# A change to a kernel

A Trainium2 kernel in Tile. Each change is traced through the code before it is run; then its result is given, and at the end why.

## The inputs

From the reference program:

~~~python
D_MODEL = 1024
BATCH = 1
SEQ = 512
DEPTH = 2
GRID_W = 64
CTX_LEN = 256
HEAD_DIM = 64
ATTN_W = D_MODEL // 2
N_Q_HEADS = ATTN_W // HEAD_DIM
N_KV_HEADS = max(1, N_Q_HEADS // 4)
GQA_GROUP = N_Q_HEADS // N_KV_HEADS
KV_W = N_KV_HEADS * HEAD_DIM
ROPE_AXIS_DIM = HEAD_DIM // 2
ROPE_THETA = 10000.0
Q_BLOCK = 128
FOURIER_W = D_MODEL // 4
FOURIER_GROUPS = 4
FOURIER_GROUP_DIM = FOURIER_W // FOURIER_GROUPS
HYENA_W = D_MODEL - ATTN_W - FOURIER_W
HYENA_BANDS = 16
HYENA_EMB = 1 + 2 * HYENA_BANDS
HYENA_FILTER_W = 64
HYENA_FAST_DECAY = 0.3
HYENA_SLOW_DECAY = 1.5
HYENA_TARGET = 1e-2
MIX_W = ATTN_W + FOURIER_W + HYENA_W
Q0 = 0
K0 = ATTN_W
V0 = K0 + KV_W
F0 = V0 + KV_W
H0 = F0 + FOURIER_W
IN_W = H0 + 3 * HYENA_W
D_FF = int(math.ceil(8 * D_MODEL / 3 / 128)) * 128
NORM_EPS = 1e-6
kernel_name = 'hybrid_attn_fourier_hyena_dit'
~~~

The reference program's inputs, by name, type and shape:

~~~text
x: float32 [1, 512, 1024]
c: float32 [1, 1024]
ctx: float32 [1, 256, 1024]
c_ctx: float32 [1024]
w_mod: float32 [2, 1024, 6144]
b_mod: float32 [2, 6144]
g_pre_mix: float32 [2, 1024]
g_post_mix: float32 [2, 1024]
g_pre_ffn: float32 [2, 1024]
g_post_ffn: float32 [2, 1024]
w_in: float32 [2, 1024, 1792]
g_q: float32 [2, 64]
g_k: float32 [2, 64]
w_fourier: float32 [2, 256, 256]
w_hy_conv: float32 [2, 3, 768]
b_hy_conv: float32 [2, 768]
hy_w1: float32 [2, 33, 64]
hy_b1: float32 [2, 64]
hy_fr1: float32 [2, 64]
hy_w2: float32 [2, 64, 64]
hy_b2: float32 [2, 64]
hy_fr2: float32 [2, 64]
hy_w3: float32 [2, 64, 512]
hy_bias: float32 [2, 256]
w_out: float32 [2, 1024, 1024]
w_up: float32 [2, 1024, 5632]
w_ffn_conv: float32 [2, 3, 5632]
b_ffn_conv: float32 [2, 5632]
w_down: float32 [2, 2816, 1024]
~~~

## The kernel

This version passes the check below. Parts that the changes do not touch are left out, as marked.

~~~python
import math
import concourse.bass as bass
import concourse.tile as tile
from concourse import mybir
from concourse.masks import make_identity
F32 = mybir.dt.float32
F32R = mybir.dt.float32r
I32 = mybir.dt.int32
AF = mybir.ActivationFunctionType
ALU = mybir.AluOpType
AX = mybir.AxisListType
PSUM = bass.MemoryType.PSUM
DRAM = bass.MemoryType.DRAM
P = 128
D = 1024
KD = 8
L = 512
C = 256
HD = 64
NH = 8
NKV = 2
DFF = 2816
MF = DFF // P
EPS = 1e-6
TWO_PI = 2.0 * math.pi
ROUND = 12582912.0
# ... lines 27 to 29 left out
PI_LO = 3.1415925
V_BMOD, V_GPM, V_GPF, V_FCW, V_FCB, V_HCW, V_HCB, V_HB = 0, 48, 56, 64, 196, 240, 258, 264
V_N = 266
class Stream:
    def __init__(self, name, T, idx):
        self.name, self.T, self.NT, self.idx = name, T, T // P, idx
def f32(ap):
    return ap.bitcast(F32)
C512, C256, CTR, CF512 = 0.216, 0.109, 0.109, 0.86
BUFS = {"M": 27, "T": 6, "L": 8, "Wr": 3, "Wh": 4, "Wl": 4, "Wm": 2}
class Net:
    def __init__(self, tc, I, out, pools):
        self.tc, self.nc, self.I, self.out = tc, tc.nc, I, out
        self.sb, self.psw, self.psn, self.dr = pools
        self.n = 0
        self.now = 0.0
        self.fillers = []
        self.X = Stream("x", L, 0)
        self.Cx = Stream("c", C, 1)
    def phase(self, s):
        pass
    def add(self, name, gen, lane="mod"):
        self.fillers.append([gen, self.now, name, lane])
    def step(self, f):
        self.phase(f[2])
        try:
            c, w = next(f[0])
        except StopIteration:
            self.fillers.remove(f)
            return
        self.now += c
        f[1] = self.now + w
    def ready(self, skip=None):
        lanes = {skip}
        for f in self.fillers:
            if f[3] not in lanes and f[1] <= self.now:
                return f
            lanes.add(f[3])
    def pump(self, g, skip=None):
        end = self.now + g
        while self.now < end:
            f = self.ready(skip)
            if f is None:
                heads = {}
                for f in self.fillers:
                    heads.setdefault(f[3], f[1])
                nxt = [v for k, v in heads.items() if k != skip]
                if not nxt or min(nxt) >= end:
                    self.now = end
                    return
                self.now = min(nxt)
                continue
            self.step(f)
    def need(self, name):
        lane = [f[3] for f in self.fillers if f[2] == name]
        while any(f[2] == name for f in self.fillers):
            f = next(f for f in self.fillers if f[3] == lane[0])
            self.pump(f[1] - self.now, lane[0])
            self.step(f)
    def go(self, name, gen, bg=0.0):
        self.phase(name)
        owed = 0.0
        for c, w in gen:
            self.now += c
            if w > 0:
                self.pump(w)
            owed += c * bg
            while owed > 0:
                f = self.ready()
                if f is None:
                    break
                t = self.now
                self.step(f)
                owed -= max(self.now - t, 0.05)
                self.now = t
            owed = min(owed, 1.0)
            self.phase(name)
    def nm(self, s):
        self.n += 1
        return f"{s}{self.n}"
    def tl(self, shape, dt, tag, s=None):
        return self.sb.tile(shape, dt, tag=tag, name=self.nm(s or tag), bufs=BUFS.get(tag, 1))
    def M(self, s, dt=F32R):
        return self.tl([P, 1024], dt, "M", s)
    def T(self, cols, s="t", dt=F32, parts=P):
        return self.tl([P, 512], dt, "T", s)[:parts, :cols]
    def small(self, s, cols, bufs=4, tag=None):
        return self.sb.tile([P, cols], F32, tag=tag or s, bufs=bufs, name=self.nm(s))
    def pw(self):
        return self.psw.tile([P, 1024], F32, tag="w", name=self.nm("pw"))
    def pn(self):
        return self.psn.tile([P, 512], F32, tag="n", name=self.nm("pn"))
    def split(self, hi, lo, src, el=None):
        nc = self.nc
        nc.scalar.copy(hi, src)
        (el or nc.vector).tensor_tensor(lo, src, f32(hi), op=ALU.subtract)
    def load_w(self, src, shape=None):
        shape = shape or [P, 1024]
        r = self.tl(shape, F32, "Wr")
        self.nc.sync.dma_start(r, src)
        h, lo = self.tl(shape, F32R, "Wh"), self.tl(shape, F32R, "Wl")
        self.split(h, lo, r)
        return h, lo
    def mm3(self, ps, l, r, first, last):
        nc = self.nc
        nc.tensor.matmul(ps, l[0], r[0], start=first, stop=False)
        nc.tensor.matmul(ps, l[0], r[1], start=False, stop=False)
        nc.tensor.matmul(ps, l[1], r[0], start=False, stop=last)
    def rsqrt(self, v, scale, eps):
        nc = self.nc
        n = v.shape[1]
        b = 4 if n == 1 else 1
        x, h, y, t = (self.small(f"rs_{c}", n, 2 * b if c == "y" else b, tag=f"rs_{c}{n}") for c in "xhyt")
        nc.vector.tensor_scalar(x, v, scale, eps, op0=ALU.mult, op1=ALU.add)
        nc.vector.tensor_scalar(h, x, -0.5, None, op0=ALU.mult)
        nc.vector.tensor_scalar(y.bitcast(I32), x.bitcast(I32), 1, None, op0=ALU.logical_shift_right)
        nc.vector.tensor_scalar(y.bitcast(I32), y.bitcast(I32), -1.0, float(0x5F3759DF), op0=ALU.mult, op1=ALU.add)
        for _ in range(3):
            nc.vector.tensor_tensor(t, y, y, op=ALU.mult)
            nc.vector.tensor_tensor(t, t, h, op=ALU.mult)
            nc.vector.scalar_tensor_tensor(y, t, 1.5, y, op0=ALU.add, op1=ALU.mult)
        return y
    def sumsq_half(self, s, src, h):
        v = src[:, h * 512 : (h + 1) * 512]
        self.nc.vector.tensor_tensor_reduce(out=self.T(512, "junk"), in0=v, in1=v, scale=1.0, scalar=0.0, op0=ALU.mult, op1=ALU.add, accum_out=s[:, h : h + 1])
    def rstd_of(self, s):
        self.nc.vector.tensor_tensor(s[:, 0:1], s[:, 0:1], s[:, 1:2], op=ALU.add)
        return self.rsqrt(s[:, 0:1], 1.0 / D, EPS)
    def row_rstd(self, src):
        s = self.small("ss", 2, 6)
        for h in range(2):
            self.sumsq_half(s, src, h)
        return self.rstd_of(s)
    def consts(self):
        nc, I = self.nc, self.I
        t = lambda n, shape: self.sb.tile(shape, F32, tag=n, bufs=1, name=n)
        self.ident = t("ident", [P, P])
        make_identity(nc, self.ident)
        cv = t("cv", [P, KD, 2])
        nc.sync.dma_start(cv, I["cvec"])
        self.cpad = t("cpad", [P, KD, 32])
        nc.vector.memset(self.cpad, 0.0)
        nc.scalar.activation(self.cpad[:, :, 0:2], cv, AF.Silu)
        self.vec = []
        for l in range(2):
            v = t(f"vec{l}", [P, V_N])
            nc.sync.dma_start(v, I["vec"][l])
            self.vec.append(v)
        self.sel = t("sel", [P, 2, P])
        nc.sync.dma_start(self.sel, I["sel"])
        self.bd = t("bd", [P, 2, P])
        nc.sync.dma_start(self.bd, I["bd"])
        self.ones = t("ones", [P, P])
        nc.vector.memset(self.ones, 1.0)
    def mod_block(self, l, b, out, tag="Wm"):
        nc, I = self.nc, self.I
        ps = self.pn()
        for q in range(4):
            w = self.tl([P, 2, 512], F32, tag, "wm")
            nc.sync.dma_start(w, I["w_mod"][l, b, q])
            for k in range(2):
                j = 2 * q + k
                g = j % 4
                nc.tensor.matmul(ps[32 * g : 32 * g + 32, :], self.cpad[:, j, :], w[:, k, :], start=j < 4, stop=j >= 4, skip_group_check=True)
            if q < 3:
                yield 0.44, 1.2
        s = self.T(512, "mods")
        nc.scalar.copy(s, ps)
        out.append(s)
        yield 0.44, 1.0
    def mod_chan(self, l, which, out, tag="Wm"):
        nc = self.nc
        vec = self.vec[l]
        A = self.small("modA", 16, 2).rearrange("p (k s) -> p k s", s=2)
        B = self.small("modB", 16, 2).rearrange("p (k s) -> p k s", s=2)
        for dst, off in ((B, 0), (A, 1)):
            blk = which * 6 + off * 2
            for h in range(2):
                o = []
                yield from self.mod_block(l, blk + h, o, tag)
                pt = self.pn()
                for c in range(4):
                    nc.tensor.transpose(pt[:, c * P : (c + 1) * P], o[0][:, c * P : (c + 1) * P], self.ident)
                view = pt.rearrange("p (c g r) -> p c r g", c=4, g=4)[:, :, 0:2, :]
                nc.vector.tensor_reduce(dst[:, 4 * h : 4 * h + 4, :], view, axis=AX.X, op=ALU.add)
                yield 0.44, 0.0
            bias = vec[:, V_BMOD + which * 24 + off * 8 : V_BMOD + which * 24 + off * 8 + 8]
            nc.vector.tensor_tensor(dst, dst, bias.unsqueeze(2).broadcast_to([P, 8, 2]), op=ALU.add)
        g = vec[:, (V_GPF if which else V_GPM) :][:, 0:8].unsqueeze(2).broadcast_to([P, 8, 2])
        nc.vector.scalar_tensor_tensor(A, A, 1.0, g, op0=ALU.add, op1=ALU.mult)
        out[l, which] = (A, B)
    def mod_gate(self, l, which, streams):
        nc, I = self.nc, self.I
        G = [self.M("G", F32) for _ in streams]
        for h in range(2):
            o = []
            yield from self.mod_block(l, which * 6 + 4 + h, o)
            bb = [self.T(512, "bb") for _ in range(2)]
            for e in range(2):
                nc.gpsimd.dma_start(bb[e], I["rows"][l, which * 2 + e, h].partition_broadcast(P))
            for st, g in zip(streams, G):
                ps = self.pn()
                nc.tensor.matmul(ps, self.sel[:, st.idx, :], o[0], start=True, stop=True)
                gh = g[:, h * 512 : (h + 1) * 512]
                nc.vector.tensor_tensor(gh, ps, bb[0], op=ALU.add)
                nc.gpsimd.tensor_tensor(gh, gh, bb[1], op=ALU.mult)
                yield CF512, 0.0
        for st, g in zip(streams, G):
            st.G[which] = g
    def norm_rows(self, st, xt, ss=None):
        st.xn = []
        for t in range(st.NT):
            r = self.rstd_of(ss[t]) if ss else self.row_rstd(xt[t])
            n = self.M("xn", F32)
            self.nc.scalar.activation(n, xt[t], AF.Copy, scale=r)
            st.xn.append(n)
    def norm_cols(self, st, AB):
        nc = self.nc
        T, NT = st.T, st.NT
        A, B = AB
        st.h = []
        kp = 512 // T
        tl = None
        for k in range(KD):
            ps = self.pn()
            for t in range(NT):
                nc.tensor.transpose(ps[:, t * P : (t + 1) * P], st.xn[t][:, k * P : (k + 1) * P], self.ident)
            tf = self.T(512, "tf")
            a, b = A[:, k, st.idx : st.idx + 1], B[:, k, st.idx : st.idx + 1]
            if k % 2 == 0:
                nc.vector.tensor_scalar(tf[:, :T], ps[:, :T], a, b, op0=ALU.mult, op1=ALU.add)
            else:
                nc.scalar.activation(tf[:, :T], ps[:, :T], AF.Identity, scale=a, bias=b)
            if k % kp == 0:
                tl = self.M("h").rearrange("p (k e t) -> p k e t", k=kp, e=2)
            hi, lo = tl[:, k % kp, 0, :], tl[:, k % kp, 1, :]
            self.split(hi, lo, tf[:, :T], nc.gpsimd if k % 3 == 2 else None)
            st.h.append((hi, lo))
            yield NT * CTR, 0.6
    def proj_acc(self, st, name, l, h, tok_ap, ncol=512):
        acc = [self.pw() for _ in range((st.NT + 1) // 2)]
        for q in range(4):
            hi, lo = self.load_w(self.I[name][l, h, q], [P, 2, 512])
            for t in range(st.NT):
                ps = acc[t // 2][:, (t % 2) * 512 : (t % 2) * 512 + ncol]
                for kk in range(2):
                    k = 2 * q + kk
                    lh = tuple(tok_ap(st, a, t) for a in st.h[k])
                    self.mm3(ps, lh, (hi[:, kk, :ncol], lo[:, kk, :ncol]), k == 0, k == KD - 1)
                yield 6 * ncol * C512 / 512, 0.0
        self.acc = [acc[t // 2][:, (t % 2) * 512 : (t % 2) * 512 + ncol] for t in range(st.NT)]
    def nat(self, st, a, t):
        return a[:, t * P : (t + 1) * P]
    def par(self, st, a, t):
        half = st.NT // 2
        par, i = t // half, t % half
        return a[:, i * 256 + par : i * 256 + 256 : 2]
    def load_gains(self, l):
        nc, I = self.nc, self.I
        gq = self.tl([P, 4, HD], F32, "gq")
        nc.sync.dma_start(gq, I["gqk"][l].partition_broadcast(P))
        nc.vector.tensor_scalar(gq[:, 0:2], gq[:, 0:2], HD**-0.5, None, op0=ALU.mult)
        self.gq = gq
    def rope_tables(self):
        nc, I = self.nc, self.I
        self.tabs = []
        for e in range(2):
            rc = self.tl([P, 2, 4, HD], F32, "L", "rc")
            nc.gpsimd.dma_start(rc, I["rope"][e])
            tab = self.sb.tile([P, 2, 4, HD], F32, tag="rtab", bufs=2, name=self.nm("rtab"))
            for s in range(2):
                nc.gpsimd.tensor_tensor(tab[:, s], rc[:, s], self.gq[:, 2 * e + s, :].unsqueeze(1).broadcast_to([P, 4, HD]), op=ALU.mult)
            self.tabs.append(tab)
# ... lines 303 to 321 left out
    def head_sumsq(self, dst, ps, n):
        nc = self.nc
        sq = self.T(n, "sq")
        nc.scalar.activation(sq, ps, AF.Square)
        nc.vector.tensor_reduce(dst, sq.rearrange("p (h d) -> p h d", d=HD), axis=AX.X, op=ALU.add)
    def proj_q(self, l, st):
        nc = self.nc
        yield from self.proj_acc(st, "w_in_t", l, 0, self.nat)
        qraw = [self.M("qraw", F32).rearrange("p (t h d) -> p t h d", t=2, d=HD) for _ in range(st.NT // 2)]
        qss = self.small("qss", st.NT * NH, 1, tag=f"qss{st.name}")
        for t in range(st.NT):
            nc.scalar.copy(qraw[t // 2][:, t % 2], self.acc[t].rearrange("p (h d) -> p h d", d=HD))
            self.head_sumsq(qss[:, t * NH : (t + 1) * NH], self.acc[t], 512)
        self.add("q" + st.name, self.post_q(st, qraw, qss), "qk")
# ... lines 336 to 339 left out
        st.Q = [self.M("Q").rearrange("p (h t) -> p h t", t=st.T) for _ in range(NH // hp)]
# ... lines 341 to 358 left out
    def alloc_kv(self):
        self.KD_ = [self.M("KDup")[:, :768] for _ in range(NKV)]
        self.KL_ = self.M("KLo")[:, :768]
        self.V_ = [self.M("V")[:, :768].rearrange("p (t c) -> p t c", c=P) for _ in range(NKV)]
# ... lines 363 to 381 left out
    def post_k(self, st, kraw, kss, kt0):
# ... lines 383 to 385 left out
        for t in range(st.NT):
            o = self.head_norm_rope(kraw[:, t], NKV, rstd[:, t * NKV : (t + 1) * NKV], 1, t, st is self.X)
            ks = self.sb.tile([P, NKV, 2, HD], F32R, tag="ks", bufs=2, name=self.nm("ks"))
# ... lines 389 to 400 left out
    def conv3(self, dst, ps, w0, w1, w2, b):
        nc = self.nc
        T = dst.shape[1]
        nc.scalar.activation(dst, ps, AF.Identity, scale=w1, bias=b)
        nc.vector.scalar_tensor_tensor(dst[:, 1:T], ps[:, 0 : T - 1], w0, dst[:, 1:T], op0=ALU.mult, op1=ALU.add)
        nc.vector.scalar_tensor_tensor(dst[:, 0 : T - 1], ps[:, 1:T], w2, dst[:, 0 : T - 1], op0=ALU.mult, op1=ALU.add)
    def proj_hyena(self, l, st):
        nc = self.nc
        vec = self.vec[l]
        n = 2 if st is self.X else 4
        tl = [self.M("uc", F32).rearrange("p (m t) -> p m t", m=n) for _ in range(4 // n)]
        ap = [t[:, m, :] for t in tl for m in range(n)]
        st.x0, st.u = ap[0:2], ap[2:4]
        for m in (2, 4, 3, 5, 0, 1):
            w = self.load_w(self.I["w_in_c"][l, m], [P, KD, P])
            ps = self.pw()[:, : st.T]
            for k in range(KD):
                self.mm3(ps, (w[0][:, k, :], w[1][:, k, :]), st.h[k], k == 0, k == KD - 1)
                if k % 2 and k < KD - 1:
                    yield 6 * C512 * st.T / 512, 0.0
            cw = [vec[:, V_HCW + 6 * j + m : V_HCW + 6 * j + m + 1] for j in range(3)]
            dst = self.T(st.T, "v") if m >= 4 else (st.x0 + st.u)[m]
            self.conv3(dst, ps, *cw, vec[:, V_HCB + m : V_HCB + m + 1])
            if m >= 4:
                nc.gpsimd.tensor_tensor(st.u[m - 4], st.u[m - 4], dst, op=ALU.mult)
            yield 6 * C512 * st.T / 512, 0.0
    def sine(self, ps, b, fr, T):
        nc = self.nc
        a = self.T(T, "sa", parts=64)
        n = self.T(T, "sn", parts=64)
        nc.vector.tensor_scalar(a, ps, b, fr, op0=ALU.add, op1=ALU.mult)
        nc.vector.tensor_scalar(n, a, 1.0 / TWO_PI, ROUND, op0=ALU.mult, op1=ALU.add)
        nc.vector.tensor_scalar(n, n, -ROUND, None, op0=ALU.add)
        for c in (CW1, CW2, CW3):
            nc.vector.scalar_tensor_tensor(a, n, -c, a, op0=ALU.mult, op1=ALU.add)
        nc.vector.tensor_scalar(a, a, PI_LO, -PI_LO, op0=ALU.min, op1=ALU.max)
        nc.scalar.activation(a, a, AF.Sin)
        return a
    def dft(self, key, st, ft, n):
        r = []
        for which in range(n):
            if key == "hdft":
                t = self.tl([P, 2, st.NT // 2, P], F32R, "L", "dft")
            else:
                t = self.tl([P, 2, st.T // 2], F32R, "L", "dft")
            self.nc.gpsimd.dma_start(t, self.I[f"{key}_{st.name}"][which, ft])
            r.append((t[:, 0], t[:, 1]))
        return r
    def half2(self, s):
        return self.T(512, s).rearrange("p (s d) -> p s d", s=2)
    def filter(self, l, st, keep):
        nc, I = self.nc, self.I
        half = st.NT // 2
        hw = self.tl([64, 132], F32, "hw")
        nc.gpsimd.dma_start(hw, I["hyw"][l])
        w3 = self.tl([64, 512], F32, "L", "hw3")
        nc.gpsimd.dma_start(w3, I["hyw3"][l])
        w1, w2 = hw[0:33, 4:68], hw[:, 68:132]
        zT = self.T(st.T, "zT", parts=33)
        nc.gpsimd.dma_start(zT, I["zT_" + st.name])
        src, w = zT, w1
        for j in range(2):
            ps = self.pn()
            nc.tensor.matmul(ps[0:64, : st.T], w, src, start=True, stop=True)
            src = self.sine(ps[0:64, : st.T], hw[:, j : j + 1], hw[:, 2 + j : 3 + j], st.T)
            w = w2
            yield CF512 * st.T / 512, 6.0
        sd = []
        acc = self.T(512, "facc")
        for t in range(st.NT):
            par, i = t // half, t % half
            ps = self.pn()
            s0 = i * 256 + par
            nc.tensor.matmul(ps, src[:, s0 : s0 + 255 : 2], w3, start=True, stop=True)
            dec = self.T(512, "dec")
            nc.gpsimd.dma_start(dec, I["decay_" + st.name][t])
            nc.vector.tensor_tensor(dec, ps, dec, op=ALU.mult)
            ab = acc if t == 0 else self.T(512, "fab")
            nc.vector.scalar_tensor_tensor(ab, dec, -1.0, dec, op0=ALU.mult, op1=ALU.max)
            if t:
                nc.gpsimd.tensor_tensor(acc, acc, ab, op=ALU.add)
            f = self.half2("fsd")
            nc.gpsimd.tensor_tensor(f[:, 0, :], dec[:, 0:256], dec[:, 256:512], op=ALU.add)
            nc.gpsimd.tensor_tensor(f[:, 1, :], dec[:, 0:256], dec[:, 256:512], op=ALU.subtract)
            q = self.M("sd").rearrange("p (e s d) -> p e s d", e=2, s=2)
            self.split(q[:, 0], q[:, 1], f)
            sd.append(q)
            yield CF512, 2.0
        ps = self.pn()
        for e in range(2):
            nc.tensor.matmul(ps[:, 0:256], self.ones, acc[:, e * 256 : (e + 1) * 256], start=e == 0, stop=e == 1)
        inv = self.T(256, "finv")
        nc.vector.reciprocal(inv, ps[:, 0:256])
        nc.vector.tensor_scalar(inv, inv, 1.0 / st.T, None, op0=ALU.mult)
        ivb = inv.unsqueeze(1).broadcast_to([P, 2, 256])
        yield CF512, 3.0
        nf = st.NT // 2
        K = []
        for ft in range(nf):
            Kt = self.M("K", F32).rearrange("p (s q d) -> p s q d", s=2, q=2)
            pe, po = self.pn(), self.pn()
            mats = self.dft("hdft", st, ft, 4)
            yield from self.dft_fwd(st, pe, po, mats, lambda t, s: (sd[t][:, 0, s, :], sd[t][:, 1, s, :]))
            ee, eo = self.half2("kee"), self.half2("keo")
            nc.vector.tensor_tensor(ee, pe.rearrange("p (s d) -> p s d", s=2), ivb, op=ALU.mult)
            nc.vector.tensor_tensor(eo, po.rearrange("p (s d) -> p s d", s=2), ivb, op=ALU.mult)
            nc.gpsimd.tensor_tensor(Kt[:, :, 0, :], ee, eo, op=ALU.add)
            nc.gpsimd.tensor_tensor(Kt[:, 0, 1, :], ee[:, 0], eo[:, 0], op=ALU.subtract)
            nc.gpsimd.tensor_tensor(Kt[:, 1, 1, :], eo[:, 1], ee[:, 1], op=ALU.subtract)
            if ft == 0:
                pm = self.pn()
                for r in range(half):
                    for e in range(2):
                        nc.tensor.matmul(pm[0:32, 0:256], mats[2][0][:, r, 0:32], sd[r][:, e, 0, :], start=r == 0 and e == 0, stop=r == half - 1 and e == 1)
                mid = self.half2("kmid")[0:1]
                nc.vector.tensor_tensor(mid[:, 0, :], pm[0:1, 0:256], inv[0:1], op=ALU.mult)
                nc.vector.tensor_copy(mid[:, 1, :], eo[0:1, 1, :])
                nc.gpsimd.tensor_scalar(Kt[0:1, 0], Kt[0:1, 0], 0.5, None, op0=ALU.mult)
                nc.gpsimd.tensor_scalar(Kt[0:1, 1], Kt[0:1, 1], 0.0, None, op0=ALU.mult)
                nc.sync.dma_start(keep["mid"], mid)
            nc.sync.dma_start(keep["K"][ft], Kt)
            K.append(Kt)
            yield half * 2 * C256, 2.0
    def dft_fwd(self, st, pe, po, mats, src):
        half = st.NT // 2
        for s in range(2):
            for ps, mat, par in ((pe, mats[2 * s], 0), (po, mats[2 * s + 1], 1)):
                for r in range(half):
                    self.mm3(ps[:, s * 256 : (s + 1) * 256], (mat[0][:, r, :], mat[1][:, r, :]), src(par * half + r, s), r == 0, r == half - 1)
            if s == 0:
                yield half * 6 * C256, 0.0
    def hyena(self, l, st, keep):
        nc = self.nc
        vec = self.vec[l]
        H, half = st.T // 2, st.NT // 2
        nf = H // P
        u = st.u
        v4 = lambda t: t.rearrange("p (s q d) -> p s q d", s=2, q=2)
        ut = []
        for t in range(st.NT):
            s0 = (t % half) * 256 + t // half
            ps = self.pn()
            for m in range(2):
                nc.tensor.transpose(ps[:, m * P : (m + 1) * P], u[m][:, s0 : s0 + 255 : 2], self.ident)
            if t % 2 == 0:
                q2 = self.M("ut").rearrange("p (t e d) -> p t e d", t=2, e=2)
            q = q2[:, t % 2]
            self.split(q[:, 0, :], q[:, 1, :], ps[:, 0:256])
            ut.append(q)
            yield 2 * CTR, 0.5
        Us, Ks = [], []
        for ft in range(nf):
            mats = self.dft("hdft", st, ft, 4)
            Kt = v4(self.M("K", F32))
            nc.sync.dma_start(Kt, keep["K"][ft])
            if ft == 0:
                mid = self.half2("kmid")[0:1]
                nc.sync.dma_start(mid, keep["mid"])
            pe, po = self.pn(), self.pn()
            yield from self.dft_fwd(st, pe, po, mats, lambda t, s: (ut[t][:, 0, :], ut[t][:, 1, :]))
            eo = self.half2("ueo")
            nc.scalar.copy(eo, po.rearrange("p (s d) -> p s d", s=2))
            ee = pe.rearrange("p (s d) -> p s d", s=2)
            U = v4(self.M("U", F32))
            nc.vector.tensor_tensor(U[:, :, 0, :], ee, eo, op=ALU.add)
            nc.vector.tensor_tensor(U[:, 0, 1, :], ee[:, 0], eo[:, 0], op=ALU.subtract)
            nc.vector.scalar_tensor_tensor(U[:, 1, 1, :], ee[:, 1], -1.0, eo[:, 1], op0=ALU.mult, op1=ALU.add)
            if ft == 0:
                cs = self.half2("ucs")[0:1]
                nc.scalar.copy(cs[:, 0, :], pe[0:1, 256:512])
                nc.scalar.copy(cs[:, 1, :], po[0:1, 256:512])
            Us.append(U)
            Ks.append(Kt)
            yield half * 6 * C256, 0.0
        Y = []
        for ft in range(nf):
            U, Kt = Us[ft], Ks[ft]
            Yt, T1 = v4(self.M("Y", F32)), v4(self.M("Y1", F32))
            nc.vector.tensor_tensor(Yt, U, Kt[:, 0].unsqueeze(1).broadcast_to([P, 2, 2, 256]), op=ALU.mult)
            nc.gpsimd.tensor_tensor(T1, U, Kt[:, 1].unsqueeze(1).broadcast_to([P, 2, 2, 256]), op=ALU.mult)
            nc.vector.tensor_tensor(Yt[:, 0], Yt[:, 0], T1[:, 1], op=ALU.subtract)
            nc.vector.tensor_tensor(Yt[:, 1], Yt[:, 1], T1[:, 0], op=ALU.add)
            F = U
            nc.vector.tensor_tensor(F[:, 0, 0], Yt[:, 0, 0], Yt[:, 0, 1], op=ALU.add)
            nc.gpsimd.tensor_tensor(F[:, 0, 1], Yt[:, 0, 0], Yt[:, 0, 1], op=ALU.subtract)
            nc.vector.tensor_tensor(F[:, 1, 0], Yt[:, 1, 0], Yt[:, 1, 1], op=ALU.subtract)
            nc.gpsimd.tensor_tensor(F[:, 1, 1], Yt[:, 1, 0], Yt[:, 1, 1], op=ALU.add)
            if ft == 0:
                kc, ks = mid[:, 0, :], mid[:, 1, :]
                a, b = self.half2("uma")[0:1], self.half2("umb")[0:1]
                nc.gpsimd.tensor_tensor(a, cs, kc.unsqueeze(1).broadcast_to([1, 2, 256]), op=ALU.mult)
                nc.gpsimd.tensor_tensor(b, cs, ks.unsqueeze(1).broadcast_to([1, 2, 256]), op=ALU.mult)
                nc.gpsimd.tensor_tensor(F[0:1, 1, 0], a[:, 0], b[:, 1], op=ALU.subtract)
                nc.gpsimd.tensor_tensor(F[0:1, 1, 1], a[:, 1], b[:, 0], op=ALU.add)
            yh, yl = v4(self.M("Yh")), v4(self.M("Yl"))
            self.split(yh, yl, F)
            Y.append((yh, yl))
        mats = [self.dft("hinv", st, ft, 4) for ft in range(nf)]
        yield 0.0, 12.0
        for m in range(2):
            ms = slice(m * P, (m + 1) * P)
            ps = self.pn()
            for par in range(2):
                o = ps[:, par * H : (par + 1) * H]
                for ft in range(nf):
                    yh, yl = Y[ft]
                    for s_ in range(2):
                        self.mm3(o, (yh[:, s_, par, ms], yl[:, s_, par, ms]), mats[ft][2 * par + s_], ft == 0 and s_ == 0, ft == nf - 1 and s_ == 1)
            tf = self.T(512, "tf")[:, : st.T]
            nc.vector.scalar_tensor_tensor(
                tf.rearrange("p (a e) -> p e a", e=2), u[m].rearrange("p (a e) -> p e a", e=2), vec[:, V_HB + m : V_HB + m + 1],
                ps[:, : st.T].rearrange("p (e a) -> p e a", e=2), op0=ALU.mult, op1=ALU.add)
            nc.gpsimd.tensor_tensor(self.mixf(st, 6 + m), tf, st.x0[m], op=ALU.mult)
            yield nf * 12 * max(C256, C256 * H / 256), 0.0
    def fourier_w(self, l):
        nc = self.nc
        w = self.half2("fw")
        nc.gpsimd.dma_start(w, self.I["w_fourier"][l])
        self.cw = [self.M("cw").rearrange("p (e s d) -> p e s d", e=2, s=2) for _ in range(2)]
        for k in range(2):
            ps = self.pn()
            for s in range(2):
                nc.tensor.matmul(ps[:, s * 256 : (s + 1) * 256], self.bd[:, s, :], w[:, k, :], start=True, stop=True)
            self.split(self.cw[k][:, 0], self.cw[k][:, 1], ps.rearrange("p (s d) -> p s d", s=2))
    def fourier(self, l, st):
        nc = self.nc
        H, half = st.T // 2, st.NT // 2
        mats = {}
        for par in range(2):
            for r in range(half):
                mt = []
                for e in range(2):
                    t = self.tl([P, st.T], F32R, "L", "fd")
                    nc.gpsimd.dma_start(t, self.I[f"fdft_{st.name}"][par, e, r])
                    mt.append(t)
                mats[par, r] = mt
        self.fourier_w(l)
        yield 1.8, 0.0
        At = {}
        for m in range(2):
            for par in range(2):
                ps = self.pn()
                for r in range(half):
                    t = par * half + r
                    fv = st.f[t // 2][:, t % 2]
                    self.mm3(ps[:, : st.T], (fv[:, 0, m * P : (m + 1) * P], fv[:, 1, m * P : (m + 1) * P]), mats[par, r], r == 0, r == half - 1)
                a = (self.M("At") if st is self.X else self.T(512, "At", F32R)).rearrange("p (e t) -> p e t", e=2)
                self.split(a[:, 0], a[:, 1], ps[:, : st.T])
                At[m, par] = a
                yield half * 3 * C512 * st.T / 512, 0.0
        cw = self.cw
        for o in range(2):
            ps = [self.pn(), self.pn()]
            for par in range(2):
                j = 0
                for m in range(2):
                    for s in range(2):
                        self.mm3(ps[par][:, :H], (cw[m][:, 0, s, o * P : (o + 1) * P], cw[m][:, 1, s, o * P : (o + 1) * P]),
                                 (At[m, par][:, 0, s * H : (s + 1) * H], At[m, par][:, 1, s * H : (s + 1) * H]), j == 0, j == 3)
                        j += 1
            od = self.T(H, "od")
            nc.scalar.copy(od, ps[1][:, :H])
            mx = self.mixf(st, 4 + o)
            nc.vector.tensor_tensor(mx[:, :H], ps[0][:, :H], od, op=ALU.add)
            nc.vector.tensor_tensor(mx[:, H:], ps[0][:, :H], od, op=ALU.subtract)
            yield 24 * C256, 0.0
    def scores(self, st, h, t):
        nc = self.nc
        NK = 768 if st is self.X else 256
        kv = h // (NH // NKV)
        hp = 1024 // st.T
        Q = st.Q[h // hp][:, h % hp]
        segs = [(0, 512), (512, 768)] if NK == 768 else [(0, 256)]
        ps = self.pw()
        qs = slice(t * P, (t + 1) * P)
        k64 = slice(64 * kv, 64 * kv + 64)
        for a, b in segs:
            nc.tensor.matmul(ps[:, a:b], Q[:, qs], self.KD_[kv][:, a:b], start=True, stop=False)
            nc.tensor.matmul(ps[:, a:b], Q[k64, qs], self.KL_[k64, a:b], start=False, stop=True)
        nm = self.small("nmax", 1, 4)
        nc.vector.tensor_reduce(nm, ps[:, :NK], axis=AX.X, op=ALU.max, negate=True)
        p = self.M("p", F32)[:, :NK]
        nc.scalar.activation(p, ps[:, :NK], AF.Exp, bias=nm, scale=1.0)
        st.p[h, t] = p
        n = NK // 2
        a = self.T(n, "psum")
        nc.gpsimd.tensor_tensor(a, p[:, :n], p[:, n:], op=ALU.add)
        while n > 96:
            n //= 2
            nc.gpsimd.tensor_tensor(a[:, :n], a[:, :n], a[:, n : 2 * n], op=ALU.add)
        if t == 0:
            st.den[h] = self.small("den", 4, 3)
        nc.vector.tensor_reduce(st.den[h][:, t : t + 1], a[:, :n], axis=AX.X, op=ALU.add)
        if t == st.NT - 1:
            nc.vector.reciprocal(st.den[h][:, : st.NT], st.den[h][:, : st.NT])
        return 2 * C512 * NK / 512
    def attention(self, st):
        nc = self.nc
        NKT = 6 if st is self.X else 2
        T, NT = st.T, st.NT
        st.p, st.den = {}, {}
        todo = [(h, t) for h in range(NH) for t in range(NT)]
        lead = NT + 1
        def ahead(n):
            c = 0.0
            for _ in range(n):
                if todo:
                    c += self.scores(st, *todo.pop(0))
            return c
# ... lines 710 to 716 left out
            def pv(kt, pT):
                v = self.V_[kv][:, kt]
                for e in range(2):
                    nc.tensor.matmul(acc, v, pT[:, e], start=kt == 0 and e == 0, stop=kt == NKT - 1 and e == 1)
# ... lines 721 to 745 left out
    def mixf(self, st, k):
        n = 1024 // st.T
        if k // n not in st.mix:
            st.mix[k // n] = self.M("mix", F32).rearrange("p (k t) -> p k t", k=n)
        return st.mix[k // n][:, k % n, :]
    def residual(self, st, t, src, which, ss=None):
        nc = self.nc
        y = st.y[t]
        r = self.rstd_of(ss) if ss is not None else self.row_rstd(y)
        nc.vector.scalar_tensor_tensor(y, y, r, st.G[which], op0=ALU.mult, op1=ALU.mult)
        x = self.tl([P, D], F32, "Wm", "xr")
        nc.sync.dma_start(x, src)
        (nc.gpsimd if t % 2 else nc.vector).tensor_tensor(y, x, y, op=ALU.add)
    def mix_out(self, l, st, src, dst):
        nc = self.nc
        T, NT = st.T, st.NT
        kp = 512 // T
        st.h = []
        for k in range(KD):
            if k % kp == 0:
                tl = self.M("mx").rearrange("p (k e t) -> p k e t", k=kp, e=2)
            v = tl[:, k % kp]
            self.split(v[:, 0], v[:, 1], self.mixf(st, k))
            st.h.append((v[:, 0], v[:, 1]))
        st.y = [self.M("y", F32) for _ in range(NT)]
# ... lines 771 to 779 left out
        for t in range(NT):
# ... lines 781 to 785 left out
            self.residual(st, t, src[t], 0, ss[t])
            nc.sync.dma_start(dst[t], st.y[t])
            yield 24 * C512, 0.0
    def ffn(self, l, streams):
        nc = self.nc
        vec = self.vec[l]
        G = 2
        for st in streams:
            st.y = [self.M("y", F32) for _ in range(st.NT)]
        both = len(streams) > 1
        X = self.X
# ... lines 797 to 862 left out
    def load_x(self, src, st):
        r = []
        for t in range(st.NT):
            x = self.M("x", F32)
            self.nc.sync.dma_start(x, src[t])
            r.append(x)
        return r
    def run(self):
        nc, I = self.nc, self.I
# ... lines 872 to 874 left out
        AB = {}
        keep = self.dr["keep"]
        X.G, Cx.G = {}, {}
        self.add("filter_c", self.filter(0, Cx, keep["c"]), "spec")
        self.add("filter_x0", self.filter(0, X, keep["x0"]), "spec")
        self.norm_rows(Cx, self.load_x(src["c"], Cx))
        self.go("mod00", self.mod_chan(0, 0, AB, "M"), 1.0)
        for l in range(2):
# ... lines 883 to 890 left out
            else:
                self.go("hyp_c", self.proj_hyena(l, Cx), 0.3)
                self.add("hyena_c", self.hyena(l, Cx, keep["c"]), "spec")
                self.add("gate00", self.mod_gate(0, 0, act))
                self.go("kvf_c", self.proj_kvf(l, Cx, True), 0.3)
# ... lines 896 to 908 left out
            if last:
                self.go("norm_x", self.norm_cols(X, AB[l, 0]))
            self.rope_tables()
            if last:
                self.need("kc")
                self.add("gate10", self.mod_gate(1, 0, act))
            self.add("mod_f", self.mod_chan(l, 1, AB))
            self.go("hyp_x", self.proj_hyena(l, X), 0.2)
            self.need(f"filter_x{l}")
            self.add("hyena_x", self.hyena(l, X, keep[f"x{l}"]), "spec")
            self.go("kvf_x", self.proj_kvf(l, X, True), 0.4)
            self.go("q_x", self.proj_q(l, X), 0.4)
            self.need("hyena_x")
            self.go("four_x", self.fourier(l, X), 0.3)
            self.need("kx")
            self.need("qx")
            self.go("attn_x", self.attention(X), 0.2)
            if last:
                self.need("gate10")
            self.need("mod_f")
            if not last:
                self.norm_rows(Cx, self.load_x(src["c"], Cx))
                self.add("norm_cf", self.norm_cols(Cx, AB[l, 1]), "norm")
            self.go("out_x", self.mix_out(l, X, src["x"], self.dr[f"x{l}"]), 0.1)
            src["x"] = self.dr[f"x{l}"]
            self.norm_rows(X, X.y)
            if not last:
                self.add("filter_x1", self.filter(1, X, keep["x1"]), "spec")
                self.add("mod10", self.mod_chan(1, 0, AB))
                self.need("norm_cf")
            self.go("norm_xf", self.norm_cols(X, AB[l, 1]))
            def tail(st, t):
                self.residual(st, t, src[st.name][t], 1)
                if last:
                    nc.sync.dma_start(self.out[t], st.y[t])
                elif st is X:
                    nc.sync.dma_start(self.dr["x2"][t], st.y[t])
                elif t == 1:
                    self.norm_rows(Cx, Cx.y)
            self.tail = tail
            self.go("ffn", self.ffn(l, act), 0.1)
            if not last:
                self.need("mod10")
                self.need("filter_x1")
                src["x"] = self.dr["x2"]
                self.norm_rows(X, X.y)
def hybrid(tc, I, out):
    eng = mybir.EngineType
    with (
        tc.tile_pool(name="sb", bufs=1) as sb,
        tc.tile_pool(name="psw", bufs=2, space=PSUM) as psw,
        tc.tile_pool(name="psn", bufs=4, space=PSUM) as psn,
        tc.tile_pool(name="dr", bufs=1, space=DRAM) as drp,
    ):
        d = lambda n, shape: drp.tile(shape, F32, name=n)
        dr = {n: d("spill_" + n, [T // P, P, D]) for n, T in (("c", C), ("x0", L), ("x1", L), ("x2", L))}
        dr["keep"] = {n: {"K": d("k_" + n, [T // 256, P, 2, 2, 256]), "mid": d("m_" + n, [1, 2, 256])} for n, T in (("c", C), ("x0", L), ("x1", L))}
        with tc.manual_schedule(engines={eng.PE, eng.Pool}):
            Net(tc, I, out, (sb, psw, psn, dr)).run()
def _hilo(a):
    import numpy as np
    a = np.asarray(a, np.float64)
    f = a.astype(np.float32)
    hi = ((f.view(np.uint32) + np.uint32(0x800)) & np.uint32(0xFFFFF000)).view(np.float32)
    lo = (a - hi.astype(np.float64)).astype(np.float32)
    lo = ((lo.view(np.uint32) + np.uint32(0x800)) & np.uint32(0xFFFFF000)).view(np.float32)
    return hi, lo
def _shape_constants():
    import numpy as np
    c = {}
    for name, T in (("x", L), ("c", C)):
        H = T // 2
        R = H // P
        ev, od, k = 2 * np.arange(H), 2 * np.arange(H) + 1, np.arange(H)
        fwd = []
        for fn in (np.cos, np.sin):
            for n in (ev, od):
                fwd.append(fn(2 * np.pi * ((n[:, None] * k[None, :]) % (2 * T)) / (2 * T)))
        alt = np.where(np.arange(H) % 2 == 0, 1.0, -1.0)
        fwd[2][:, 0] = alt
        fwd[3][:, 0] = alt
        def tiles(m):
            h, l = _hilo(m)
            return np.stack([a.reshape(R, P, -1).transpose(1, 0, 2) for a in (h, l)], 1)
        c[f"hdft_{name}"] = np.stack([tiles(m).reshape(P, 2, R, R, P).transpose(3, 0, 1, 2, 4) for m in fwd])
        c[f"hinv_{name}"] = np.stack([tiles(fwd[j].T).transpose(2, 0, 1, 3) for j in (0, 2, 1, 3)])
        sc = 1.0 / math.sqrt(T * 64)
        fd = []
        for n in (ev, od):
            ang = 2 * np.pi * ((n[:, None] * k[None, :]) % T) / T
            m = np.concatenate([np.cos(ang), np.sin(ang)], 1) * sc
            fd.append(np.stack([a.reshape(R, P, T) for a in _hilo(m)]))
        c[f"fdft_{name}"] = np.stack(fd)
        f = np.float32
        t = np.linspace(0.0, 1.0, T, dtype=f)[:, None]
        bands = np.linspace(1e-4, 15, 16, dtype=f)
        ang = f(2.0 * math.pi) * np.arange(T, dtype=f)[:, None] / f(T) * bands[None, :]
        z = np.concatenate([t, np.cos(ang), -np.sin(ang)], -1).astype(f)
        c[f"z_{name}"] = z
        deltas = np.abs(np.linspace(math.log(1e-2) / 1.5, math.log(1e-2) / 0.3, 256, dtype=f))
        dec = np.exp(-t * deltas[None, :]).astype(f)
        two = np.concatenate([dec, dec], 1)
        two[0, 256:] = 0.0
        perm = np.concatenate([ev, od])
        c[f"decay_{name}"] = two[perm].reshape(T // P, P, 512)
    for name in "xc":
        c["zT_" + name] = c.pop("z_" + name).T.copy()
    f = np.float32
    row = np.repeat(np.arange(L // 64, dtype=f), 64)
    col = np.tile(np.arange(64, dtype=f), L // 64)
    inv = f(10000.0) ** (-np.arange(0, 32, 2, dtype=f) / f(32))
    ar, ac = row[:, None] * inv[None, :], col[:, None] * inv[None, :]
    cos = np.concatenate([np.cos(ar), np.cos(ar), np.cos(ac), np.cos(ac)], 1)
    sin = np.concatenate([-np.sin(ar), np.sin(ar), -np.sin(ac), np.sin(ac)], 1)
    perm = np.concatenate([np.arange(0, L, 2), np.arange(1, L, 2)])
# ... lines 1024 to 1041 left out
def _layout(i):
# ... lines 1043 to 1048 left out
    a["w_mod"] = i["w_mod"].reshape(2, 4, 2, P, 12, 512).transpose(0, 4, 1, 3, 2, 5)
    cols = lambda v, n: v.reshape(2, n, P).transpose(0, 2, 1)
    a["vec"] = np.concatenate(
        [cols(i["b_mod"], 48), cols(i["g_pre_mix"], 8), cols(i["g_pre_ffn"], 8), cols(i["w_ffn_conv"], 132), cols(i["b_ffn_conv"], 44),
         cols(i["w_hy_conv"], 18), cols(i["b_hy_conv"], 6), cols(i["hy_bias"], 2)], 2)
    b = i["b_mod"].reshape(2, 6, D)
    a["rows"] = np.stack([b[:, 2], i["g_post_mix"], b[:, 5], i["g_post_ffn"]], 1).reshape(2, 4, 2, 1, 512)
# ... lines 1056 to 1071 left out
def kernel(**inputs):
    import concourse.bacc as _bacc
    from concourse.bass_utils import run_bass_kernel_spmd as _run
    nc = _bacc.Bacc("TRN2", target_bir_lowering=False, num_devices=1)
    arrays = {**_layout(inputs), **_shape_constants()}
    I = {n: nc.dram_tensor(n, v.shape, mybir.dt.from_np(v.dtype), kind="ExternalInput").ap() for n, v in arrays.items()}
    out = nc.dram_tensor("out_0", (L // P, P, D), F32, kind="ExternalOutput").ap()
    with tile.TileContext(nc) as tc:
        hybrid(tc, I, out)
    r = _run(nc, [arrays], core_ids=[0])
    return r.results[0]["out_0"].reshape(1, L, D)
~~~

## The check

Each version is built for the chip and then run in the instruction-level simulator with its race detector on. The run must end, and the outputs must be finite and agree with the reference within bounds. A version can fail by a data race, a semaphore race, a deadlock, NaN or inf, wrong values, a read of memory that it has not written, or a refusal by the build. The simulator fills memory that was never written with NaN and refuses most reads of bytes that still belong to an earlier tile. Tile gives a tile its slot at its first write; tiles of one tag take their slots in the order in which the code first writes them, while other ready work may be reordered; a deadlock over slots is found when the kernel is built.

## Change 1, to the kernel above

~~~diff
--- before.py
+++ after.py
@@ -113,6 +113,8 @@
         return self.tl([P, 1024], dt, "M", s)
     def T(self, cols, s="t", dt=F32, parts=P):
         return self.tl([P, 512], dt, "T", s)[:parts, :cols]
+    def Ld(self, cols, s, parts=P):
+        return self.tl([P, 512], F32, "L", s)[:parts, :cols]
     def small(self, s, cols, bufs=4, tag=None):
         return self.sb.tile([P, cols], F32, tag=tag or s, bufs=bufs, name=self.nm(s))
     def pw(self):
@@ -224,7 +226,7 @@
         for h in range(2):
             o = []
             yield from self.mod_block(l, which * 6 + 4 + h, o)
-            bb = [self.T(512, "bb") for _ in range(2)]
+            bb = [self.Ld(512, "bb") for _ in range(2)]
             for e in range(2):
                 nc.gpsimd.dma_start(bb[e], I["rows"][l, which * 2 + e, h].partition_broadcast(P))
             for st, g in zip(streams, G):
@@ -456,7 +458,7 @@
         w3 = self.tl([64, 512], F32, "L", "hw3")
         nc.gpsimd.dma_start(w3, I["hyw3"][l])
         w1, w2 = hw[0:33, 4:68], hw[:, 68:132]
-        zT = self.T(st.T, "zT", parts=33)
+        zT = self.Ld(st.T, "zT", parts=33)
         nc.gpsimd.dma_start(zT, I["zT_" + st.name])
         src, w = zT, w1
         for j in range(2):
@@ -472,9 +474,10 @@
             ps = self.pn()
             s0 = i * 256 + par
             nc.tensor.matmul(ps, src[:, s0 : s0 + 255 : 2], w3, start=True, stop=True)
+            win = self.Ld(512, "win")
+            nc.gpsimd.dma_start(win, I["decay_" + st.name][t])
             dec = self.T(512, "dec")
-            nc.gpsimd.dma_start(dec, I["decay_" + st.name][t])
-            nc.vector.tensor_tensor(dec, ps, dec, op=ALU.mult)
+            nc.vector.tensor_tensor(dec, ps, win, op=ALU.mult)
             ab = acc if t == 0 else self.T(512, "fab")
             nc.vector.scalar_tensor_tensor(ab, dec, -1.0, dec, op0=ALU.mult, op1=ALU.max)
             if t:
@@ -554,8 +557,8 @@
             Kt = v4(self.M("K", F32))
             nc.sync.dma_start(Kt, keep["K"][ft])
             if ft == 0:
-                mid = self.half2("kmid")[0:1]
-                nc.sync.dma_start(mid, keep["mid"])
+                mid = self.Ld(512, "kmid", 1).rearrange("p (s d) -> p s d", s=2)
+                nc.gpsimd.dma_start(mid, keep["mid"])
             pe, po = self.pn(), self.pn()
             yield from self.dft_fwd(st, pe, po, mats, lambda t, s: (ut[t][:, 0, :], ut[t][:, 1, :]))
             eo = self.half2("ueo")
@@ -614,7 +617,7 @@
             yield nf * 12 * max(C256, C256 * H / 256), 0.0
     def fourier_w(self, l):
         nc = self.nc
-        w = self.half2("fw")
+        w = self.Ld(512, "fw").rearrange("p (s d) -> p s d", s=2)
         nc.gpsimd.dma_start(w, self.I["w_fourier"][l])
         self.cw = [self.M("cw").rearrange("p (e s d) -> p e s d", e=2, s=2) for _ in range(2)]
         for k in range(2):
@@ -963,7 +966,7 @@
         d = lambda n, shape: drp.tile(shape, F32, name=n)
         dr = {n: d("spill_" + n, [T // P, P, D]) for n, T in (("c", C), ("x0", L), ("x1", L), ("x2", L))}
         dr["keep"] = {n: {"K": d("k_" + n, [T // 256, P, 2, 2, 256]), "mid": d("m_" + n, [1, 2, 256])} for n, T in (("c", C), ("x0", L), ("x1", L))}
-        with tc.manual_schedule(engines={eng.PE, eng.Pool}):
+        with tc.manual_schedule(engines={eng.PE}):
             Net(tc, I, out, (sb, psw, psn, dr)).run()
 def _hilo(a):
     import numpy as np
~~~

### Trace

1. The hunks in order.
 - New helper `Ld`: a `[P, 512]` F32 tile of tag "L".
 - `mod_gate`: the two `bb` tiles per half move from tag "T" (6 slots) to "L" (8 slots).
 - `filter`: `zT` moves from "T" to "L".
 - `filter` loop: the decay window goes to a new "L" tile `win`; `dec` stays in "T" and becomes output only.
 - `hyena`: `mid` moves from "T" to "L", and its load moves from `nc.sync` to `nc.gpsimd`.
 - `fourier_w`: `fw` moves from "T" to "L".
 - `manual_schedule`: Pool is dropped, PE stays.

2. Space. `BUFS` gives "L" 8 slots. Its existing tiles are `rc` (2·4·64 = 512 words), `hdft` for X (2·2·128 = 512), `hinv` for X (2·256 = 512) and `fd` (512). The new tiles are `[P, 512]` F32, also 2 KiB per partition. The slot maximum does not grow and "T" keeps its size, so the space sum is unchanged.

3. Operands. `nc.vector.tensor_tensor(dec, ps, win, op=ALU.mult)` has one PSUM input and one SBUF input, which the Trainium skill's PSUM page allows: at most one tensor input from PSUM on VectorE. `win` is written whole, 512 columns on 128 partitions, by its DMA before the multiply. `zT` is sliced to 33 partitions and `st.T` columns, and the matmul reads exactly that slice. `mid` is `[1, 2, 256]`, matching `keep["mid"]`, F32 to F32, so the gpsimd queue casts nothing. `fw` becomes `[P, 2, 256]` through the same rearrange as `half2`. These close.

4. Does moving `mid` to another queue leave a DRAM dependency open? `filter` writes `keep["mid"]` with `nc.sync.dma_start(keep["mid"], mid)`, and `hyena` reads the same DRAM tile. `keep` holds tiles from `tile_pool(..., space=DRAM)`, so the read after write is tracked and gets a semaphore whatever the queue. Closed.

5. Does dropping Pool from the manual schedule leave a race? Pool instructions use pool tiles, whose reads and writes Tile tracks; reordering keeps those dependencies. For instance `acc += ab` in `filter` is a chain over one tile. No raw semaphores appear in the printed lines. What remains is slot order per tag, which follows first writes in the code. PE is still in code order: `engines={eng.PE}`. Closed for races.

6. Live "L" tiles in `filter`, X stream (NT = 4, half = 2). `w3` is written first, then `zT`; `zT` is last read by the first matmul. The loop writes `win` for t = 0, 1, 2, 3, and each is last read by the multiply in the same trip. `w3` stays live until t = 3. Then `dft` takes 4 tiles at ft = 0 and 4 at ft = 1, each group read before the next is written in code. The peak is far below 8. No release that an allocation needs lies behind it in the generator's own order.

7. `hyena`, X (nf = 2). At ft = 0, 4 matrices plus `mid` make 5. At ft = 1, 4 more matrices make 9 first writes, but the ft = 0 matrices are read by `dft_fwd` before that. `mid` is last read by `a` and `b` in the Y loop, printed before `mats = [self.dft("hinv", ...)]`. The 8 `hinv` tiles then need 8 slots, and every earlier reader is behind them in code. So this generator alone closes at exactly 8, with none spare across `yield 0.0, 12.0`.

8. Can `mod_gate` take "L" in that window? It holds 2 `bb` tiles per half, in lane "mod", while `hyena_x` is in lane "spec". A `bb` first written between the hinv loads and the hinv matmuls would have to wait for a hinv release. `tensor_tensor(gh, ps, bb[0])` would then hold a `pn` bank, and only 4 exist. At l = 1 `gate10` is queued before `hyp_x`, which spends 24 yields of about 1.3 at `bg` 0.2, roughly 6.2, against about 5.2 for one stream of gate. So it is mostly gone before the hinv loads. For l = 0 the deciding schedule lies partly in left-out lines of `run`. This one is only possible, not shown.

9. `fourier`, X. The loops are `for par in range(2)`, `for r in range(half)`, `for e in range(2)`, with `half = 4 // 2 = 2`. First trip: par 0, r 0 writes `fd` tiles 1 and 2. Then par 0, r 1 writes 3 and 4; par 1, r 0 writes 5 and 6; the last, par 1, r 1, writes 7 and 8. All eight are kept in `mats[par, r]`. "L" has 8 slots, so all are taken.

10. Next in code is `self.fourier_w(l)`, with no yield between. Its `w = self.Ld(512, "fw")...` followed by `nc.gpsimd.dma_start(w, self.I["w_fourier"][l])` is the ninth first write of the tag. It needs the release of one `fd` tile. When is the first `fd` tile read for the last time? In `self.mm3(ps[:, : st.T], ..., mats[par, r], ...)` with m = 1, par = 0, r = 0. Those matmuls follow `fourier_w` in code.

11. Could these matmuls run before the `fw` load? `fourier_w` issues `nc.tensor.matmul(ps[...], self.bd[:, s, :], w[:, k, :], ...)` on PE, which needs `w`. PE is still scheduled by hand in code order, so the mm3 calls on `fd` stand behind these four matmuls. The cycle is: the `fw` DMA waits for a slot, the slot for the m = 1 mm3, that mm3 for the `bd` matmuls in PE order, and the `bd` matmuls for the `fw` DMA. Freeing Pool does not help, because the cycle goes through PE and the tag's slots.

12. Could the order of the tag let `fw` in before the last `fd`? First writes of one tag follow the code, so `fw` is ninth. Before the change `fw` sat in "T", which took no "L" slot; that is why exactly 8 sufficed. For Cx, `half` is 1, so 4 `fd` tiles plus `fw` make 5, which closes. The X call `self.go("four_x", self.fourier(l, X), 0.3)` is reached in the first layer as well as the second.

13. Weighing. Operands, space and DRAM ordering close. The gate interplay of step 8 is possible only. The ninth "L" tile in `fourier` for X is certain on every schedule, and a slot cycle is found when the kernel is built, before any value is computed. The forecast is a deadlock over the "L" slots at `fw`.

Verdict before the run: it deadlocks (chance of passing: 3 in 100).

### Result

The version deadlocked.

~~~text
DeadlockException: Deadlock detected!
Tile xr1170_4893 (needed by I-4894, InstDMACopy from kernel.py::760) is waiting for a slot of tag 'Wm' of pool 'sb' (bufs=2); all of that tag's slots are held by xr1156_4791, xr1163_4842.
Tile fw747_3138 (needed by I-3139, InstDMACopy from kernel.py::621) is waiting for a slot of tag 'L' of pool 'sb' (bufs=8); all of that tag's slots are held by fd739_3122, fd740_3124, fd741_3126, fd742_3128, fd743_3130, fd744_3132, fd745_3134, fd746_3136.
Tile Wh1139_4722 (needed by I-4724, InstTensorCopy from kernel.py::126) is waiting for a slot of tag 'Wh' of pool 'sb' (bufs=4); all of that tag's slots are held by Wh1103_4530, Wh1114_4583, Wh1122_4628, Wh1132_4680.
Tile Wr1147_4738 (needed by I-4739, InstDMACopy from kernel.py::131) is waiting for a slot of tag 'Wr' of pool 'sb' (bufs=3); all of that tag's slots are held by Wr1138_4720, Wr1141_4726, Wr1144_4732.
If the tiles on a line above must be live at the same time, raise bufs= for their tag or give some of them another tag.
  line 1082, in kernel: with tile.TileContext(nc) as tc:
~~~

## Trying a fix

Steps 9 to 11 found this: `fw747` is the ninth "L" tile, behind the eight named holders `fd739` to `fd746`. The `xr1170`, `Wh1139` and `Wr1147` waits are likely downstream. The repair to try puts `fw` and its readers before the `fd` loads, keeping it in "L".

~~~diff
--- before.py
+++ after.py
@@ -629,4 +629,5 @@
         nc = self.nc
         H, half = st.T // 2, st.NT // 2
+        self.fourier_w(l)
         mats = {}
         for par in range(2):
@@ -638,5 +639,4 @@
                     mt.append(t)
                 mats[par, r] = mt
-        self.fourier_w(l)
         yield 1.8, 0.0
         At = {}
~~~

`fw` becomes the first "L" write of `fourier`, and the eighth `fd` needs at most its release by the `bd` matmuls, which need no `fd`. PE order, "M" order, "psn" order and space stay unchanged. The remaining risk is a gate's `bb` pair waiting behind eight `fd` or `hinv` tiles while its sums hold "psn" banks, or an "L" user in left-out lines. Both look less likely than a pass. Chance of passing: 85 in 100.

The patched version passed the check.

The pass confirms that `fw` first and the eight `fd` after it builds and computes right; the patched version was not run on a chip. It cures the fault and keeps every part of the change. With the other slots free, the eighth `fd` load waits for the `bd` matmuls. That the other waiting lines were downstream was a guess, which the pass bears out. No other printed place needs mending.

## Why change 1 failed

The rules that decide are two. First writes of one tag follow the code, which is the rule given under the check, and PE is kept in code order, which is the code's `manual_schedule(engines={eng.PE})`. So a tile must not ask for a full tag's slot when its own reader stands ahead of the last reader of every holder on an engine kept in code order.

In the first kernel the call had the same place, but `w = self.half2("fw")` drew on tag "T".

On a chip. The build stops while the instructions are being ordered, so no program exists and nothing reaches a chip.

The trace in hindsight. The forecast was right, by the real cause; steps 9 to 11 decided it and hold. Step 2's list of "L" tiles leaves out `hw3` (`[64, 512]`, also 512 words a partition), which does not change its sum. Recounted: `hyp_x` gives 24 yields of 1.296, about 6.2 at `bg` 0.2; the gate for one stream costs 2·(4·0.44 + 0.86) = 5.24. Step 8 rested partly on left-out lines of `run` and named only a possible clash of `bb` with the `hinv` loads. The patched version keeps those lines and builds, so its order meets no such deadlock.

To carry over. When a tile moves into another tag, count that tag's live tiles at the point of its first write; if they fill every slot, check that the last reader of at least one is not behind the new tile's own reader on an engine kept in code order.
